# A change to a kernel

A Trainium2 kernel in raw Bass. Each change is traced through the code before it is run; then its result is given, and at the end why.

## The inputs

From the reference program:

~~~python
D_MODEL = 1024
BATCH = 1
SEQ = 1024
DEPTH = 2
N_META = 16
HEAD_DIM = 64
RWKV_HEADS = 8
RWKV_WIDTH = RWKV_HEADS * HEAD_DIM
DECAY_LORA = 64
ICLR_LORA = 64
GATE_LORA = 160
GN_EPS = 64e-5
MLA_HEADS = 8
QK_NOPE_DIM = 64
QK_ROPE_DIM = 32
V_HEAD_DIM = 64
Q_LORA_RANK = 256
KV_LORA_RANK = 256
ROPE_THETA = 10000.0
ATTN_BLOCK = 128
MLA_WIDTH = MLA_HEADS * V_HEAD_DIM
D_FF = 2816
CONV_WIDTH = 3
N_BRANCHES = 2
RWKV_COLS = 3 * RWKV_WIDTH + DECAY_LORA + ICLR_LORA + GATE_LORA
MLA_COLS = Q_LORA_RANK + KV_LORA_RANK + QK_ROPE_DIM
GATE_COLS = N_BRANCHES * D_MODEL
IN_COLS = RWKV_COLS + MLA_COLS + GATE_COLS
DEEPNORM_ALPHA = float((2 * DEPTH) ** 0.25)
DEEPNORM_BETA = float((8 * DEPTH) ** -0.25)
LN_EPS = 1e-5
RMS_EPS = 1e-6
kernel_name = "hybrid_rwkv7_mla_convffn_deepnorm"
~~~

The reference program's inputs, by name, type and shape:

~~~text
x: float32 [1, 1024, 1024]
meta_tokens: float32 [16, 1024]
ln_in_g: float32 [1024]
ln_in_b: float32 [1024]
w_in: float32 [2, 1024, 4416]
mu_shift: float32 [2, 1824]
w0: float32 [2, 512]
w_lora_up: float32 [2, 64, 512]
a0: float32 [2, 512]
a_lora_up: float32 [2, 64, 512]
g_lora_up: float32 [2, 160, 512]
k_k: float32 [2, 512]
k_a: float32 [2, 512]
r_k: float32 [2, 8, 64]
lnx_g: float32 [2, 512]
lnx_b: float32 [2, 512]
q_norm_g: float32 [2, 256]
w_uq: float32 [2, 256, 768]
kv_norm_g: float32 [2, 256]
w_uk: float32 [2, 256, 512]
w_uv: float32 [2, 256, 512]
w_proj_rwkv: float32 [2, 512, 1024]
w_proj_mla: float32 [2, 512, 1024]
w_out: float32 [2, 1024, 1024]
ln1_g: float32 [2, 1024]
ln1_b: float32 [2, 1024]
w_up: float32 [2, 1024, 5632]
conv_w: float32 [2, 3, 5632]
conv_b: float32 [2, 5632]
w_down: float32 [2, 2816, 1024]
ln2_g: float32 [2, 1024]
ln2_b: float32 [2, 1024]
~~~

## The kernel

This version passes the check below. Parts that the changes do not touch are left out, as marked.

~~~python
import itertools
import math
from contextlib import ExitStack
import concourse.bass as bass
from concourse import mybir
F32 = mybir.dt.float32
F32R = mybir.dt.float32r
ACT = mybir.ActivationFunctionType
ALU = mybir.AluOpType
AX = mybir.AxisListType
P = 128
DM = 1024
SEQ = 1024
META = 16
T = SEQ + META
# ... lines 16 to 18 left out
NW = 348
TP = NB * NW
CH = 104
NC = T // CH
HEADS = 8
BLK = 128
# ... lines 25 to 32 left out
HD = 64
RW = HEADS * HD
RT = RW // P
DECAY_LORA, ICLR_LORA, GATE_LORA = 64, 64, 160
G1 = GATE_LORA - P
# ... lines 38 to 40 left out
NOPE, ROPE = 64, 32
# ... lines 42 to 70 left out
    def __init__(self, sem, credit=0, step=1):
        self.sem, self.credit, self.step = sem, credit, step
    def of(self, n):
        return n * self.step + self.credit * self.step
    def give(self, eng):
        eng.sem_inc(self.sem, self.credit * self.step)
class Steps:
    def __init__(self, sem, names):
        self.sem, self.names, self.per, self.at = sem, list(names), len(names), 0
        assert len(set(self.names)) == self.per, self.names
    def give(self, eng):
        eng.sem_inc(self.sem, self.per)
    def did(self, ins, name):
        assert self.names[self.at] == name, (self.names[self.at], name)
        self.at = (self.at + 1) % self.per
        ins.then_inc(self.sem, 1)
    def of(self, i, name, back=0):
        value = i * self.per + (1 - back) * self.per + self.names.index(name) + 1
        assert not isinstance(value, int) or value > 0, (i, name, back)
        return value
class Phase:
    FIRST = 180
    LATE = 3
    def __init__(self, nc, *names):
        self.nc, self.names = nc, names
    def __enter__(self):
        self.stack = ExitStack()
        self.sems = [self.stack.enter_context(self.nc.semaphore(n, num=self.FIRST + i)) for i, n in enumerate(self.names)]
        self.block_cm = self.nc.Block()
        self.block = self.block_cm.__enter__()
        return self.block, self.sems
    def __exit__(self, *e):
        self.block_cm.__exit__(*e)
        nums = sorted(s.num for s in self.sems)
        assert nums == list(range(nums[0], nums[0] + len(nums)))
        self.nc.all_engine_barrier(sems_to_clear=range(nums[0], nums[-1] + 1))
        self.stack.close()
def build(nc, a, out):
    ds = bass.ds
    cursor = [0]
    def place(name, shape, dt, at):
        n = 4
        for s in shape[1:]:
            n *= s
        t = nc.alloc_sbuf_tensor_at(name, shape, dt, offset=at)
        cursor[0] = at + (n + 31) // 32 * 32
        return t
    def after(name, shape, dt=F32):
        return place(name, shape, dt, cursor[0])
    cursor[0] = 16512
# ... lines 121 to 123 left out
    w_at = cursor[0]
# ... lines 125 to 138 left out
    base = cursor[0]
# ... lines 140 to 163 left out
    def nrange(n):
        return slice(n * NW, (n + 1) * NW)
    def product(bank, kt, lhs_hi, lhs_lo, rhs_hi, rhs_lo, ready=None):
        last = None
# ... lines 168 to 191 left out
        for _ in range(n):
            nc.tensor.matmul(psum[0:CH, bank, 0:4 * CH], ident[0:CH, 0:CH], pair_mask[:, :], start=True, stop=True)
    def product32(bank, pairs):
        last = None
# ... lines 196 to 236 left out
    cursor[0] = base + 4 * (TP + 1) + 12
# ... lines 238 to 273 left out
    with Phase(nc, "const_loaded", "inv_loaded", "act_steps", "dve_steps", "pool_steps", "pe_tr", "pe_rows", "rows_loaded", "first0_in", "first1_in", "ident_in", "first_up", "diag_zero", "diag_in",
# ... lines 275 to 282 left out
        def _(sp):
# ... lines 284 to 292 left out
            for n in range(DEPTH):
# ... lines 294 to 306 left out
                sp.dma_start(vrow[n][0][14:15, ROPE:ROPE + G1], a["mu_shift"][n, 14 * P:RCOLS].rearrange("(a n) -> a n", a=1)).then_inc(rows_loaded, 16)
# ... lines 308 to 397 left out
        def _(pool):
            pools.give(pool)
            def split_first(u, slot):
                pool.wait_ge(first_in[u % 2], 16 * (u // 2 + 1))
                pools.did(nc.gpsimd.tensor_tensor(w_hi3[slot][:, :], w_raw[u % 2][:, :], consts[:, 4:5].broadcast_to([P, 1024]), ALU.mult), f"whi{u}")
                pool.wait_ge(pools.sem, pools.of(0, f"whi{u}"))
                pools.did(nc.gpsimd.tensor_tensor(w_lo3[slot][:, :], w_raw[u % 2][:, :], w_hi3[slot][:, :], ALU.subtract), f"wlo{u}")
            def low_first(u):
                pool.wait_ge(acts.sem, acts.of(0, f"whi{u}"))
                pools.did(nc.gpsimd.tensor_tensor(w_lo3[u][:, :], w_raw[u][:, :], w_hi3[u][:, :], ALU.subtract), f"wlo{u}")
            pool.wait_ge(dves.sem, dves.of(0, "const4"))
            low_first(0)
            for g, chunks in enumerate(in_groups):
                c0, n = chunks[0], len(chunks)
                for k in range(KD):
                    pool.wait_ge(acts.sem, acts.of(0, f"hi{g}_{k}"))
                    pools.did(nc.gpsimd.tensor_tensor(h_lo[:, k, c0 * CH:(c0 + n) * CH], hst[(g * KD + k) % 4][:, 0:n * CH],
                                                      h_hi[:, k, c0 * CH:(c0 + n) * CH], ALU.subtract), f"lo{g}_{k}")
                    if (g, k) == (0, 1):
                        low_first(1)
                if g == 0:
                    split_first(2, 2)
# ... lines 420 to 481 left out
    def landing(name, l, n):
        return landings.enter_context(nc.semaphore(f"{name}{l}", num=Phase.FIRST - 1 - Phase.LATE * l - n))
# ... lines 484 to 486 left out
    def layer(l):
        w_in_v = a["w_in"][l].rearrange("(k p) n -> p k n", p=P)
        vecs = vecs_of[l]
        cursor[0] = base
        gd1 = after("gd1", [P, TP + 1])
        gd0_at = cursor[0]
        gd0 = after("gd0", [P, TP])
        lora_x = after("lora_x", [P, TP])
        rwkv_base = cursor[0]
# ... lines 496 to 523 left out
        cursor[0] = qn_at
# ... lines 525 to 531 left out
        cursor[0] = pair_at
# ... lines 533 to 543 left out
        cursor[0] = early_at
# ... lines 545 to 555 left out
        with Phase(nc, "raw0_loaded", "raw1_loaded", "hi_done", "split", "used", "act_steps", "dve_steps", "pe_tile",
# ... lines 557 to 570 left out
            def _(sp):
# ... lines 572 to 606 left out
                for i in range(2):
                    sp.wait_ge(u_dves.sem, u_dves.of(0, f"rr{i}"))
                    for e in range(4):
                        sp.dma_start(q_d[4 * i + e, NOPE:QK, :], rot[0][e * ROPE:(e + 1) * ROPE, :]).then_inc(stored_r, 16)
# ... lines 611 to 636 left out
            def _(pool):
                for n in range(2):
                    nc.gpsimd.tensor_tensor(w_hi[n][:, :], w_raw[1 - n][:, :], consts[:, 4:5].broadcast_to([P, 1024]), ALU.mult).then_inc(hi_done, 1)
                    pool.wait_ge(hi_done, n + 1)
                    nc.gpsimd.tensor_tensor(w_lo[n][:, :], w_raw[1 - n][:, :], w_hi[n][:, :], ALU.subtract).then_inc(split, 1)
                nc.gpsimd.memset(nm[0][:, :, :].bitcast(F32), 0.0).then_inc(early_done, 1)
                pool.wait_ge(early_done, 1)
                pool.wait_ge(split, 2)
                pool.wait_ge(used, 3)
                pool.wait_ge(mla_w, 16 * 10)
                flat = "p k n -> p (k n)"
                for kind, i in split_order:
                    if kind == "w":
                        hi, raw, lo = (x[i][:, :, :].rearrange(flat) for x in (up_hi, up_w, up_lo))
                        width = LT * up_w[i].shape[2]
                        nc.gpsimd.tensor_tensor(hi, raw, consts[:, 4:5].broadcast_to([P, width]), ALU.mult).then_inc(up_high, 1)
                        pool.wait_ge(up_high, i + 1)
                        nc.gpsimd.tensor_tensor(lo, raw, hi, ALU.subtract).then_inc(up_low, 1)
                    else:
                        pool.wait_ge(lat_high, i + 1)
                        nc.gpsimd.tensor_tensor(lat_lo[:, i, :], latent[:, i, :], lat_hi[i // LT][:, i % LT, :], ALU.subtract).then_inc(up_low, 1)
                for e in range(2):
                    for x, (raw, hi) in enumerate(((k_raw0[e], k_hi0[e]), (q_raw0[e], q_hi0[e]))):
                        if e and x:
                            continue
                        pool.wait_ge(early_hi[e], 2)
                        nc.gpsimd.tensor_tensor((k_lo0, q_lo0)[x][e][:, :], raw[:, :], hi[0:QK, :], ALU.subtract).then_inc(early_lo, 1)
            @block.tensor
            def _(pe):
# ... lines 666 to 674 left out
                pe.wait_ge(acts.sem, acts.of(0, "sq0"))
                tile(2, 2)
                pe.wait_ge(acts.sem, acts.of(0, "sq1"))
                squares(3, 0)
                keep_warm(7, 2)
                pe.wait_ge(acts.sem, acts.of(0, "sq2"))
# ... lines 681 to 683 left out
                pe.wait_ge(acts.sem, acts.of(0, "sq3"))
# ... lines 685 to 687 left out
                for n, (kind, i) in enumerate(tiles):
                    if n == 0:
                        pe.wait_ge(acts.sem, acts.of(0, "gd1"))
# ... lines 691 to 731 left out
            def _(act):
# ... lines 733 to 744 left out
                def rms(t, n, name, bias):
                    act.wait_ge(pe_tile, n)
                    if n == 2:
                        act.wait_ge(dves.sem, dves.of(0, "n1"))
# ... lines 749 to 751 left out
                def high(n):
                    act.wait_ge(dves.sem, dves.of(0, f"n{n}"))
                    nc.scalar.activation(lat_hi[n // LT][:, n % LT, :], latent[:, n, :], ACT.Copy).then_inc(lat_high, 1)
# ... lines 755 to 774 left out
                for e in range(2):
                    act.wait_ge(pair_in[e], 32)
                    for dst, raw in ((q_hi0[e], q_raw0[e]), (k_hi0[e], k_raw0[e])):
                        nc.scalar.activation(dst[0:QK, :], raw[:, :], ACT.Copy).then_inc(early_hi[e], 1)
# ... lines 779 to 831 left out
        cursor[0] = rwkv_base
# ... lines 833 to 837 left out
        cursor[0] = ident_at + 512
# ... lines 839 to 845 left out
        cursor[0] = raw1_at + 4 * row_bytes
# ... lines 847 to 931 left out
        with Phase(nc, "pe_steps", "act_steps", "dve_steps", "pool_steps", "qk00_in", "qk01_in", "qk10_in", "qk11_in", "v0_in", "v1_in", "y0_out",
# ... lines 933 to 960 left out
            def _(sp):
# ... lines 962 to 969 left out
                def load_values(g):
                    if g >= 2:
                        sp.wait_ge(pes.sem, pes.of(0, f"O{PS * (g - 1) - 1}"))
                    cols = slice(g * P, (g + 1) * P)
                    full = (NKB - 1) * BLK
                    sp.dma_start(vh[g % 2][:, 0:NKB - 1, :], v_rows[0:full, cols].rearrange("(b p) d -> p b d", p=BLK)).then_inc(v_in[g % 2], 16)
                    sp.dma_start(vh[g % 2][0:T - full, NKB - 1, :], v_rows[full:T, cols]).then_inc(v_in[g % 2], 16)
# ... lines 977 to 984 left out
                for u in range(2):
                    sp.dma_start(kview(KD)(w_raw[u]), w_in_v[:, :, 3 * RW + u * P:3 * RW + (u + 1) * P]).then_inc(next_in, 16)
# ... lines 987 to 997 left out
            def _(pool):
# ... lines 999 to 1026 left out
                for n in range(NS):
# ... lines 1028 to 1030 left out
                    if quarter_at(n):
                        u, q = quarter_at(n)
                        cols = slice(256 * q, 256 * q + 256)
                        pool.wait_ge(next_in, 32)
                        nc.gpsimd.tensor_tensor(w_hi[u][:, cols], w_raw[u][:, cols], consts[:, 4:5].broadcast_to([P, 256]), ALU.mult).then_inc(next_hi, 1)
                        pool.wait_ge(next_hi, 4 * u + q + 1)
                        nc.gpsimd.tensor_tensor(w_lo[u][:, cols], w_raw[u][:, cols], w_hi[u][:, cols], ALU.subtract).then_inc(next_lo, 1)
# ... lines 1038 to 1042 left out
            def _(pe):
# ... lines 1044 to 1071 left out
                def scores(n, e):
# ... lines 1073 to 1082 left out
                    keys, cols = slice(c * BLK, c * BLK + kb), slice(q0, q0 + w)
# ... lines 1084 to 1139 left out
            def _(act):
# ... lines 1141 to 1160 left out
                for n in range(NS):
# ... lines 1162 to 1168 left out
                    if s in HALF_AT and g + 1 < RT:
# ... lines 1170 to 1173 left out
                        for h in range(2):
                            cols = slice(h * TP // 2, (h + 1) * TP // 2)
# ... lines 1176 to 1219 left out
        cursor[0] = rwkv_base
# ... lines 1221 to 1227 left out
        cursor[0] = rwkv_base
# ... lines 1229 to 1297 left out
            def _(pool):
                def weight_sums(k):
                    b = k % 2
                    a11, a21, a12, a22 = (wsum[b][:, q, :] for q in range(4))
                    pool.wait_ge(wsum_in[b], 64 * (k // 2 + 1))
                    sums.did(nc.gpsimd.tensor_tensor(a22, a21, a22, ALU.add), f"s1_{k}")
                    pool.wait_ge(sums.sem, sums.of(0, f"s1_{k}"))
                    sums.did(nc.gpsimd.tensor_tensor(a21, a11, a21, ALU.subtract), f"s3_{k}")
                    pool.wait_ge(sums.sem, sums.of(0, f"s3_{k}"))
                    sums.did(nc.gpsimd.tensor_tensor(a11, a22, a11, ALU.subtract), f"s2_{k}")
                    pool.wait_ge(sums.sem, sums.of(0, f"s2_{k}"))
                    sums.did(nc.gpsimd.tensor_tensor(a12, a12, a11, ALU.subtract), f"s4_{k}")
                used.give(pool)
                sums.give(pool)
                pool.sem_inc(hi_done.sem, 2)
                for u in range(nt):
                    split_unit(pool, u + 2, u % 2, u // 2 + 1, loaded, hi_done, split, (used.sem, used.of(u + 1)))
                    if u < KF:
                        weight_sums(u)
                pool.wait_ge(first_in[0], 16)
                pool.wait_ge(used.sem, used.of(nt + 1))
                split_next(pool, 0, first_hi, first_lo)
            @block.tensor
            def _(pe):
                def tile(u, s):
                    pe.wait_ge(split.sem, split.of(u + 1))
                    product(pset[s], KD, wtile(w_hi[s], KD), wtile(w_lo[s], KD), hk(h_hi), hk(h_lo)).then_inc(used.sem, 1)
                pe.sem_inc(used.sem, 1)
                tile(1, 1)
                with pe.Fori(0, nt // 2) as i:
                    for s in range(2):
                        pe.wait_ge(apre.sem, apre.of(0, ("raw_a", "raw_b")[s]))
                        pe.wait_ge(acts.sem, acts.of(i, f"raw{s}", 1))
                        tile(i * 2 + (2 + s), s)
                pe.wait_ge(lora_in, 32)
                pe.wait_ge(apre.sem, apre.of(0, "tanh"))
                for s in range(2):
                    rows = slice(s * DECAY_LORA, P if s else DECAY_LORA)
                    pe.wait_ge(acts.sem, acts.of(nt // 2 - 1, f"raw{s}"))
                    product32(pset[s], [(w_l[rows, :], lora_x[rows, :])]).then_inc(lora_up, 1)
                keep_warm(7, 3)
                pe.wait_ge(lora_up, 2)
            @block.scalar
            def _(act):
                apre.give(act)
                acts.give(act)
                for s in range(2):
                    outs[s].give(act)
                for s in range(2):
                    act.wait_ge(used.sem, used.of(s + 1))
                    act.wait_ge(dpre.sem, dpre.of(0, "pad1"))
                    apre.did(nc.scalar.activation(chunks3(raw_p[s][:, 1:TP + 1]), pset[s], ACT.Copy), ("raw_a", "raw_b")[s])
                act.wait_ge(dpre.sem, dpre.of(0, "m_c"))
                apre.did(nc.scalar.activation(lora_x[0:DECAY_LORA, :], lora_x[0:DECAY_LORA, :], ACT.Tanh), "tanh")
                apre.did(nc.scalar.activation(gd0[:, :], gd0[:, :], ACT.Sigmoid), "sg0")
                apre.did(nc.scalar.activation(gd1[ROPE:ROPE + G1, 1:TP + 1], gd1[ROPE:ROPE + G1, 1:TP + 1], ACT.Sigmoid), "sg1")
                with act.Fori(0, nt // 2) as i:
                    for s in range(2):
                        act.wait_ge(used.sem, used.of(i * 2 + (3 + s)))
                        act.wait_ge(dves.sem, dves.of(i, f"m{s}", 1))
                        acts.did(nc.scalar.activation(chunks3(raw_p[s][:, 1:TP + 1]), pset[s], ACT.Copy), f"raw{s}")
                        act.wait_ge(dves.sem, dves.of(i, f"m{s}"))
                        act.dma_start(rkv_d[i * 2 + s], mixed_p[s][:, :]).then_inc(outs[s].sem, 16)
                act.wait_ge(outs[0].sem, outs[0].of(nt // 2))
            @block.vector
            def _(dve):
                dpre.give(dve)
                dves.give(dve)
                def shift(raw, d, dst, m, rows, names, me, d_done):
                    me.did(nc.vector.tensor_tensor(d[rows, :], raw[rows, 0:TP], raw[rows, 1:TP + 1], ALU.subtract), names[0])
                    dve.wait_ge(me.sem, d_done)
                    me.did(nc.vector.scalar_tensor_tensor(dst, d[rows, :], m, raw[rows, 1:TP + 1], ALU.mult, ALU.add), names[1])
                for s in range(2):
                    dpre.did(nc.vector.memset(raw_p[s][:, 0:1], 0.0), f"pad{s}")
                for s, dst in enumerate((lora_x, gd0)):
                    n = "ab"[s]
                    dve.wait_ge(apre.sem, apre.of(0, "raw_" + n))
                    shift(raw_p[s], diff[s], dst[:, :], vecs[:, 12 + s:13 + s], slice(0, P), ("d_" + n, "m_" + n), dpre, dpre.of(0, "d_" + n))
                rows = slice(ROPE, ROPE + G1)
                shift(gd1, diff2, gd1[rows, 1:TP + 1], vecs[rows, 14:15], rows, ("d_c", "m_c"), dpre, dpre.of(0, "d_c"))
                dve.wait_ge(dpre.sem, dpre.of(0, "m_c"))
                with dve.Fori(0, nt // 2) as i:
                    for s in range(2):
                        dve.wait_ge(dves.sem, dves.of(i, f"m{s}", 1))
                        dves.did(nc.vector.tensor_copy(mu[s][:, :], vecs[:, ds(i * 2 + s, 1)]), f"mu{s}")
                        dve.wait_ge(acts.sem, acts.of(i, f"raw{s}"))
                        dve.wait_ge(outs[s].sem, outs[s].of(i))
                        shift(raw_p[s], diff[s], mixed_p[s][:, :], mu[s][:, :], slice(0, P), (f"d{s}", f"m{s}"), dves, dves.of(i, f"d{s}"))
        cursor[0] = gate_end
        gst = [after(f"gst{i}", [P, TP]) for i in range(2)]
        rest_at = cursor[0]
        cursor[0] = rwkv_base
# ... lines 1390 to 1394 left out
        cursor[0] = rest_at
# ... lines 1396 to 1432 left out
        with Phase(nc, "raw0_loaded", "raw1_loaded", "pe_steps", "act_steps", "dve_steps",
# ... lines 1434 to 1630 left out
            def _(dve):
                dves.give(dve)
                nc.vector.memset(mid[:, NC:NC + 1], 0.0).then_inc(mid_pad, 1)
# ... lines 1634 to 1716 left out
        cursor[0] = rwkv_base
        cursor[0] = chunks_end
# ... lines 1719 to 1723 left out
        assert cursor[0] <= 229344 - 4 * RT * NC, cursor[0]
        cursor[0] = w_at
# ... lines 1726 to 1731 left out
        assert cursor[0] <= w_end, cursor[0]
# ... lines 1733 to 1736 left out
        def at_stage(k):
            return [c if 0 <= c < NC else None for c in (k, k + 1, k + 2)]
        pe_n, act_n, dve_n = [], [], []
        for k in range(-2, NC):
# ... lines 1741 to 1743 left out
            pe_n += only(s, "R#") + only(n, "Y#_0") + only(s, "U#") + only(f, "A#_0", "A#_1") + only(n, "X#", "XT#_0")
            pe_n += only(s, "H#") + only(f, "A#_2", "A#_3") + only(n, "Y#_1") + only(s, "O#") + only(f, "A#_4", "A#_5")
            pe_n += only(n, "XT#_1") + only(f, "tr#_0", "tr#_1", "tr#_2", "A#_6", "A#_7", "tr#_3")
# ... lines 1747 to 1754 stand in the diff
            B_AT, B_Y0, B_Y1, B_X, B_XT, B_S0, B_S1 = 0, 2, 3, 4, 5, 6, 7
            TRB = (2, 4, 3, 2)
            @block.sync
            def _(sp):
                for c in range(2):
                    sp.sem_inc(chunk_in[c], 32)
                def chunk(c):
                    if c >= 3:
                        sp.wait_ge(pes.sem, pes.of(0, f"O{c - 3}"))
                    sp.dma_start(pc[c % 3][:, :, :], prep_d[c]).then_inc(chunk_in[c % 3], 16)
                    sp.dma_start(vc[c % 3][:, :, :], rkv_d[2 * RT:3 * RT, :, c * CH:(c + 1) * CH].rearrange("j p t -> p j t")).then_inc(chunk_in[c % 3], 16)
                for c in range(NC):
                    if c >= 2:
                        chunk(c)
                        sp.wait_ge(dves.sem, dves.of(0, f"xte{c - 2}"))
# ... lines 1770 to 1775 stand in the diff
                pes.give(pe)
                def in_halves(bank, cols, lhs, rhs_, start=True, stop=True, shared=False):
                    for rows in (slice(0, HD), slice(HD, CH)):
                        last = mm(psum[rows, bank, cols], lhs[:, rows], rhs_, start=start, stop=stop, skip_group_check=shared)
                    return last
                def wide(h):
                    return slice(h * SB2, (h + 1) * SB2)
                def transposes(c, j):
# ... lines 1784 to 1786 left out
                    if c == 0 and j == 0:
                        pe.wait_ge(centre_done, 1)
# ... lines 1789 to 1792 left out
                def pairs(c, j):
# ... lines 1794 to 1796 left out
                    for e in range(2):
# ... lines 1798 to 1801 left out
                        rows = slice(e * HD, (e + 1) * HD)
# ... lines 1803 to 1833 left out
                def right_sides(c):
                    pe.wait_ge(acts.sem, acts.of(0, f"tok{c}_{RT - 1}"))
                    pe.wait_ge(dves.sem, dves.of(0, f"am{c}_{HEADS - 1}"))
                    if c >= 1:
                        pe.wait_ge(dves.sem, dves.of(0, f"h{c - 1}b1"))
# ... lines 1839 to 1853 left out
                def state_terms(c):
# ... lines 1855 to 1860 left out
                    for j in range(RT):
                        for e in range(2):
                            rows, cols = slice(e * HD, (e + 1) * HD), slice(j * P + e * HD, j * P + (e + 1) * HD)
                            mm(psum[rows, B_S0, cols], t_[:, j, 2 * P + e * HD:2 * P + (e + 1) * HD], t_[:, j, rows], start=(j == 0), stop=False, skip_group_check=True)
                    for j in range(RT):
                        for e in range(2):
                            rows, cols = slice(e * HD, (e + 1) * HD), slice(j * P + e * HD, j * P + (e + 1) * HD)
# ... lines 1868 to 1879 left out
                for k in range(-2, NC):
                    s, n, f = at_stage(k)
                    if k == -1:
                        keep_warm(7, 2)
                        pe.wait_ge(zeros, NZERO)
# ... lines 1885 to 1913 left out
            def _(act):
                acts.give(act)
                for k in range(-2, NC):
                    s, n, f = at_stage(k)
                    if s is not None:
                        act.wait_ge(pes.sem, pes.of(0, f"R{s}"))
                        acts.did(nc.scalar.activation(rhs[:, :, :].rearrange("p h d -> p (h d)"), psum[0:CH, B_S0, :], ACT.Copy), f"rhs{s}")
                        act.wait_ge(pes.sem, pes.of(0, f"U{s}"))
# ... lines 1922 to 1927 stand in the diff
                            acts.did(nc.scalar.activation(tokc[f % 2][:, j, :], psum[0:CH, TRB[j], 0:3 * P], ACT.Copy), f"tok{f}_{j}")
            @block.vector
            def _(dve):
                tt = nc.vector.tensor_tensor
                dves.give(dve)
                nc.vector.scalar_tensor_tensor(centre[:, :], head_ones[:, :], -1.0 / HD, ident[:, :], ALU.mult, ALU.add).then_inc(centre_done, 1)
# ... lines 1934 to 1945 left out
                def wide(bank, rows=CH):
                    return psum[0:rows, bank, 0:HEADS * SB2]
# ... lines 1948 to 1972 left out
                def state_update(c):
                    dve.wait_ge(pes.sem, pes.of(0, f"H{c}"))
                    new = psum[:, B_S0, :].rearrange("p (j d) -> p j d", j=RT)
                    for e in range(2):
                        rows, cols = slice(e * HD, (e + 1) * HD), slice(e * HD, (e + 1) * HD)
                        dves.did(tt(st_bd[rows, :, cols], st_bd[rows, :, cols], new[rows, :, cols], ALU.add), f"h{c}a{e}")
                    for e in range(2):
                        rows, cols = slice(e * HD, (e + 1) * HD), slice(e * HD, (e + 1) * HD)
                        mine(f"h{c}a{e}")
                        dves.did(tt(st_bd[rows, :, cols], st_bd[rows, :, cols], decay[rows, :, c:c + 1].broadcast_to([HD, RT, HD]), ALU.mult), f"h{c}b{e}")
                for k in range(-2, NC):
# ... lines 1984 to 1988 left out
                    if k == -2:
                        nc.vector.memset(ym0[:, :, :], 0.0).then_inc(zeros, 1)
                        nc.vector.memset(st_bd[:, :, :], 0.0).then_inc(zeros, 1)
                        nc.vector.memset(y[:, :, T:TP], 0.0).then_inc(zeros, 1)
                        dve.wait_ge(zeros, NZERO)
# ... lines 1994 to 2005 left out
                    if f is not None:
# ... lines 2007 to 2009 left out
                        if f >= 2:
                            dve.wait_ge(pes.sem, pes.of(0, f"U{f - 2}"))
# ... lines 2012 to 2026 stand in the diff
        bon_in = place("bon_in", [P, RT, TP], F32, mid_at)
        grs = place("grs", [P, RT, TP], F32, mid_at + 4 * RT * TP)
        x_hi = place("x_hi", [P, RT, TP], F32R, TOP)
        x_lo = place("x_lo", [P, RT, TP], F32R, TOP + 4 * RT * TP)
        x_raw = place("x_raw", [P, RT, TP], F32, TOP + 4 * RT * TP)
        cursor[0] = low_at
# ... lines 2033 to 2039 stand in the diff
        low_row = [low_at + ROW * i for i in range(3)]
        tot = place("tot", [P, TP], F32, low_row[2])
# ... lines 2042 to 2045 left out
        cursor[0] = low_row[2] + ROW
        ab = after("ab", [P, KD])
        db = after("db", [P, MF])
        assert cursor[0] <= TOP, (cursor[0], TOP)
        NCONV = 2
        BACK_FIRST, BACK_LAST = (0, 4), (1, 5, 2, 6, 3, 7)
# ... lines 2052 to 2054 left out
        piece_hi_w = place("piece_hi_w", [P, 7, WP], F32R, mid_at)
        piece_lo_w = place("piece_lo_w", [P, 7, WP], F32R, mid_at + 7 * 4 * WP)
        acc_row = mid_at + 14 * 4 * WP
        assert acc_row + ROW <= low_at
        raw_g = place("raw_g", [P, 2, WP], F32, w_at)
        raw_v = place("raw_v", [P, 2, WP], F32, w_at + 4096)
        sum1, sum2, sum4 = (place(f"sum{n}", [P, WP], F32, w_at + 8192 + 2048 * i) for i, n in enumerate((1, 2, 4)))
        w_row = [w_at + 14336 + ROW * i for i in range(2)]
        assert w_row[1] + ROW <= w_end
# ... lines 2064 to 2066 left out
        t_at = {1: (base + TB, base), 2: (base + 2 * TB + 64 + TB, base + 2 * TB + 64), 3: (TOP, TOP + TB), 4: (TOP + 3 * TB, TOP + 2 * TB)}
        assert t_at[2][0] + TB <= mid_at and t_at[4][0] + 2 * ROW <= 229344 and t_at[1][0] + 2 * ROW <= t_at[2][1]
# ... lines 2069 to 2102 left out
        ring_d, _ = pieces("ring_d", 2, TOP + KF * PAIR)
        assert TOP + KF * PAIR + 4 * PAIR <= 229344
        ring_e, _ = pieces("ring_e", 1, low_row[1])
# ... lines 2106 to 2116 left out
        cursor[0] = lsq_end
# ... lines 2118 to 2121 left out
        cursor[0] = lsq_end
# ... lines 2123 to 2126 left out
        class ShiftedNorm:
            def __init__(self, sems, more, g_col, b_col, mean_bank, var_bank):
                self.pe = Steps(sems[0], ["C0", "C1", "C2", "mean", "sums", "var"])
                self.act = Steps(sems[1], [f"cc{b}" for b in range(NB)] + [f"sq{k}" for k in range(KD)] + ["dd", "ln", "rs"] + [f"hi{k}" for k in range(KD)] + more)
# ... lines 2131 to 2138 left out
                self.dve = Steps(sems[2], dve)
# ... lines 2140 to 2233 left out
        class HalfNorm:
            def __init__(self, sems, g_col, b_col, final):
                self.pe = Steps(sems[0], ["e_mean", "e_var", "C", "mean", "sums", "var"])
# ... lines 2237 to 2244 left out
                self.act = Steps(sems[1], act)
# ... lines 2246 to 2259 left out
                self.dve = Steps(sems[2], dve)
# ... lines 2261 to 2597 left out
        with Phase(nc, "m_raw0_loaded", "m_raw1_loaded", "m_hi_done", "m_split", "m_used", "o_steps", "n1_pe", "n1_act", "n1_dve",
                   "raw0_loaded", "raw1_loaded", "hi_done", "split", "early_in", "pe_steps", "act_steps", "dve_steps", "pads", "x_rest_in",
                   "n2_pe", "n2_act", "n2_dve", "next0_in", "next1_in", "next_hi", "next_lo", "ab_done", "pe_down", "dve_down",
                   "g_pe", "g_act", "g_dve", "g_all_in", "y_rest_in", "gate0_in", "gate1_in", "x0_in", "h_summed", "x1_in", "m1_steps", "m_rounded", "next_up", "first_sum", "turned", "stored",
# ... lines 2602 to 2605 left out
            outs = Steps(sm[5], ["r0", "t0", "r1", "t1"])
            n1 = ShiftedNorm(sm[6:9], [f"acc{k}" for k in BACK_FIRST + BACK_LAST], V_L1G, V_L1B, pset[1], pset[0])
            loaded, hi_done, split = (Count(sm[9], 0, 16), Count(sm[10], 0, 16)), Count(sm[11]), Count(sm[12], 2)
            early_in = sm[13]
            pes, acts, dves = Steps(sm[14], pe_n), Steps(sm[15], act_n), Steps(sm[16], dve_n)
# ... lines 2611 to 2614 left out
            pdn, ddn = Steps(sm[27], pdn_n), Steps(sm[28], ddn_n)
            f_out, early_split = sm[45:47], sm[47]
            slot_in, slot_hi, slot_lo = sm[48:51], Steps(sm[51], [f"w{u}" for u in range(NU)]), Steps(sm[52], [f"w{u}" for u in range(NU)])
            p_hi, p_sum, p_lo = Steps(sm[53], piece_n), Steps(sm[54], sum_n), Steps(sm[55], piece_n)
            ring_in, x_q_in, y_q_in, z_q_in = sm[56:58], sm[58], sm[59], sm[60:62]
            eva, evd, ssum = Steps(sm[62], eva_n), Steps(sm[63], evd_n), Steps(sm[64], ssum_n)
            w_his, w_los = Steps(sm[65], wpiece_n), Steps(sm[66], wpiece_n[:7] + [f"t4_{k}" for k in range(MF)] + wpiece_n[7:])
            tsum, this, tlos = Steps(sm[67], tsum_n), Steps(sm[68], thi_n), Steps(sm[69], tlo_n)
# ... lines 2623 to 2631 stand in the diff
            x_in, h_summed = (sm[36], sm[38], sm[75]), sm[37]
            m1s = Steps(sm[39], ["m0", "z0", "lo0", "m1", "z1", "lo1"])
            def x_landed(k):
# ... lines 2635 to 2665 left out
            def _(sp):
# ... lines 2667 to 2675 left out
                    unit(s, s, RT, w_ml_v[:, :, s * P:(s + 1) * P])
                for k in (2, 3):
                    sp.dma_start(x_raw[:, k, :], ymla_d[k]).then_inc(x_in[2], 16)
# ... lines 2679 to 2686 stand in the diff
                for s in range(2):
                    unit(KD + s, s, RT, w_rw_v[:, :, s * P:(s + 1) * P])
                for s in range(2):
                    gate_row(0, s, 0, (gd.sem, gd.of(0, f"z{KD - 2 + s}")))
# ... lines 2691 to 2736 left out
                for k in range(KD):
                    sp.wait_ge(n1.dve.sem, n1.dve.of(0, f"n{k}"))
# ... lines 2739 to 2810 left out
            def _(pool):
# ... lines 2812 to 2833 left out
                pool.wait_ge(n1.dve.sem, n1.dve.of(0, f"d{KD - 1}"))
# ... lines 2835 to 2855 left out
            def _(pe):
# ... lines 2857 to 2864 left out
                    pes.did(product(pset[0], KD, wtile(early_hi, KD), wtile(early_lo, KD), hk(h_hi), hk(h_lo)), "g1")
# ... lines 2866 to 2926 left out
                def high_ready(k):
                    pe.wait_ge(n1.act.sem, n1.act.of(0, f"hi{k}"))
                def low_ready(k):
                    pe.wait_ge(n1.dve.sem, n1.dve.of(0, f"lo{k}"))
                def variance(j):
                    if j >= 2:
                        pe.wait_ge(ga.sem, ga.of(0, f"ln{j - 2}"))
                    pe.wait_ge(ga.sem, ga.of(0, f"sq{j}"))
# ... lines 2935 to 2948 stand in the diff
                    pe.wait_ge(*free)
                    product(pset[1 - s], kt, wtile(w_hi[s], kt), wtile(w_lo[s], kt), hk(x_hi_), hk(x_lo_), ready).then_inc(m_used.sem, 1)
                def y_ready(k):
                    pe.wait_ge(gd.sem, gd.of(0, f"lo{k}"))
                def m_ready(k):
                    pe.wait_ge(m1s.sem, m1s.of(k // 2, f"lo{k % 2}"))
                def x_ready(k):
                    pe.wait_ge(gd.sem, gd.of(0, f"xl{k}"))
                for j in range(RT):
                    variance(j)
                for k in range(KD):
                    free = (ga.sem, ga.of(0, f"ln{k + 2}")) if k < 2 else (gd.sem, gd.of(0, f"z{k - 2}"))
# ... lines 2961 to 2963 left out
                for s in range(2):
                    merged(KD + s, s, RT, y_hi, y_lo, (gd.sem, gd.of(0, f"z{KD - 2 + s}")), y_ready if s == 0 else None)
# ... lines 2966 to 2970 left out
                n1.pe.give(pe)
                def shift_inside(k):
                    if k == 0:
                        pe.wait_ge(outs.sem, outs.of((SHIFT - 1) // 2, f"t{(SHIFT - 1) % 2}"))
                        shift_pe(pe, n1, 0)
                        shift_pe(pe, n1, 1)
                    if k == 3:
                        pe.wait_ge(n1.act.sem, n1.act.of(0, "cc0"))
# ... lines 2979 to 3008 left out
            def _(act):
                acts.give(act)
                ga.give(act)
                def square(j):
                    ga.did(nc.scalar.activation(grs[:, j, :], y[:, j, :], ACT.Square), f"sq{j}")
                def log(j):
                    act.wait_ge(gp.sem, gp.of(0, f"S{j}"))
                    ga.did(nc.scalar.activation(chunks3(grs[:, j, :]), pset[1 - j % 2], ACT.Ln, bias=EPS_GN, scale=1.0 / HD), f"ln{j}")
                def x_high(k):
                    act.wait_ge(*x_landed(k))
                    ga.did(nc.scalar.activation(x_hi[:, k, :], x_raw[:, k, :], ACT.Copy), f"xh{k}")
# ... lines 3020 to 3023 left out
                square(3)
                log(1)
                x_high(1)
# ... lines 3027 to 3032 stand in the diff
                for j in range(RT):
                    act.wait_ge(gd.sem, gd.of(0, f"g{NB * j + NB - 1}"))
                    ga.did(nc.scalar.activation(y_hi[:, j, :], gt[j % 2][:, :], ACT.Copy), f"hi{j}")
                act.wait_ge(gd.sem, gd.of(0, f"lo{RT - 1}"))
                with act.Fori(0, HALF) as i:
                    for s in range(2):
                        act.wait_ge(m1s.sem, m1s.of(i, f"z{s}"))
                        nc.scalar.activation(m_hi[:, ds(i * 2 + s, 1), :].rearrange("p o t -> p (o t)"), mt[:, :], ACT.Copy).then_inc(m_rounded, 1)
                n1.act.give(act)
                shifted_act(act, n1)
                nc.scalar.activation(ab[:, :], vecs[:, V_L1B:V_L1B + KD], ACT.Copy, scale=ALPHA).then_inc(ab_done, 1)
                act.wait_ge(ab_done, 1)
                def carried(part):
                    act.wait_ge(acc_in[part], 16 * len((BACK_FIRST, BACK_LAST)[part]))
                    for k in (BACK_FIRST, BACK_LAST)[part]:
                        n1.act.did(nc.scalar.activation(acc[:, k, :], acc[:, k, :], ACT.Identity, bias=ab[:, k:k + 1], scale=ALPHA), f"acc{k}")
# ... lines 3049 to 3057 left out
                def taken(p, x_):
                    bank = pset["gv".index(x_)]
# ... lines 3060 to 3064 left out
                def region_free(act):
                    act.wait_ge(tsum.sem, tsum.of(0, f"4_{MF - 1}"))
                    act.wait_ge(acc_out, 16 * KD)
                    act.wait_ge(n1.dve.sem, n1.dve.of(0, f"lo{KD - 1}"))
# ... lines 3069 to 3180 left out
                def next_high(s):
                    act.wait_ge(next_in[s], 16)
                    act.wait_ge(pdn.sem, pdn.of(0, done_name(2, 2)))
                    nc.scalar.activation(w_hi[s][:, :], w_raw[s][:, :], ACT.Copy).then_inc(next_hi, 1)
# ... lines 3185 to 3195 left out
                if l + 1 < DEPTH:
                    act.wait_ge(next_in[0], 32)
                    act.wait_ge(pdn.sem, pdn.of(0, done_name(*down_units[-1][1:])))
                    nc.scalar.activation(w_hi3[2][:, :], w_raw[0][:, :], ACT.Copy).then_inc(next_hi, 1)
                tail_act(act, n2, turned)
            @block.vector
            def _(dve):
# ... lines 3203 to 3209 left out
                gd.give(dve)
                one = lambda ap: ap.rearrange("p o t -> p (o t)")
                def mine(name):
                    dve.wait_ge(gd.sem, gd.of(0, name))
                def x_high(k):
                    dve.wait_ge(*x_landed(k))
                    gd.did(nc.vector.tensor_copy(x_hi[:, k, :], x_raw[:, k, :]), f"xh{k}")
                def x_low(k):
                    if k % 2:
                        dve.wait_ge(ga.sem, ga.of(0, f"xh{k}"))
                    else:
                        mine(f"xh{k}")
                    gd.did(nc.vector.tensor_tensor(x_lo[:, k, :], x_raw[:, k, :], x_hi[:, k, :], ALU.subtract), f"xl{k}")
                def attended(k):
# ... lines 3224 to 3226 left out
                    gd.did(nc.vector.tensor_tensor(chunks3(z[:, k, :]), pset[1 - k % 2], chunks3(gbuf[k % 2][:, :]), ALU.mult), f"z{k}")
                def normalised(j):
                    t = gt[j % 2]
                    if j >= 2:
                        mine(f"lo{j - 2}")
                    dve.wait_ge(ga.sem, ga.of(0, f"rs{j}"))
# ... lines 3233 to 3239 stand in the diff
                    for m in (2 * q, 2 * q + 1):
                        j, n = divmod(m, NB)
                        mine(f"b{j}")
                        part = gt[j % 2][:, nrange(n)]
                        gd.did(nc.vector.tensor_tensor(part, part, psum[:, 6 + m % 2, 0:NW], ALU.mult), f"g{m}")
                def low(j):
                    dve.wait_ge(ga.sem, ga.of(0, f"hi{j}"))
                    gd.did(nc.vector.tensor_tensor(y_lo[:, j, :], gt[j % 2][:, :], y_hi[:, j, :], ALU.subtract), f"lo{j}")
                x_high(0)
                x_low(0)
                x_high(2)
# ... lines 3251 to 3256 stand in the diff
                gated(0)
                normalised(1)
                attended(2)
# ... lines 3260 to 3276 left out
                with dve.Fori(0, HALF) as i:
                    for s in range(2):
# ... lines 3279 to 3282 left out
                        m1s.did(nc.vector.tensor_tensor(chunks3(mt[:, :]), pset[1 - s], chunks3(gbuf[s][:, :]), ALU.mult), f"m{s}")
# ... lines 3284 to 3292 left out
                for k in range(KD):
# ... lines 3294 to 3301 left out
                    if k == SHIFT:
                        dve.wait_ge(n1.pe.sem, n1.pe.of(0, f"C{NB - 1}"))
# ... lines 3304 to 3378 left out
                def block_sum(p, name):
                    uv0, uv1, ug1 = (two(row(p, x_)[:, 2 + c * TD:2 + (c + 1) * TD]) for x_, c in (("uv", 0), ("uv", 1), ("ug", 1)))
                    bank, other, out, after_ = {"U2": (2, uv0, uv0, "P6"), "R5": (4, uv0, uv1, "P5"), "C22": (6, uv1, uv1, "P7"),
# ... lines 3382 to 3407 left out
                def down_taken(u):
# ... lines 3409 to 3412 left out
                    else:
                        dve.wait_ge(n1.act.sem, n1.act.of(0, f"acc{j + MF}"))
# ... lines 3415 to 3428 left out
                dve.wait_ge(pes.sem, pes.of(0, "g0"))
# ... lines 3430 to 3485 left out
    nc.all_engine_barrier(sems_to_clear=range(Phase.FIRST - Phase.LATE * DEPTH, Phase.FIRST))
# ... lines 3487 to 3530 left out
~~~

## The check

Each version is built for the chip and then run in the instruction-level simulator with its race detector on. The run must end, and the outputs must be finite and agree with the reference within bounds. A version can fail by a data race, a semaphore race, a deadlock, NaN or inf, wrong values, a read of memory that it has not written, or a refusal by the build. The simulator fills memory that was never written with NaN and refuses most reads of bytes that still belong to an earlier tile.

## Change 1, to the kernel above

~~~diff
--- before.py
+++ after.py
@@ -1747,8 +1747,12 @@
             act_n += only(s, "rhs#", "un#", "y#") + only(f, "tok#_0", "tok#_1", "tok#_2", "tok#_3")
             dve_n += only(n, "ym#_0") + only(f, "am#_0", "am#_1") + only(n, "x#", "xt#_0") + only(f, "am#_2", "am#_3") + only(s, "h#a0", "h#a1", "h#b0", "h#b1")
             dve_n += only(n, "ym#_1") + only(f, "am#_4", "am#_5") + only(n, "xt#_1") + only(f, "xe#", "am#_6", "am#_7", "xte#")
-        with Phase(nc, "pe_steps", "act_steps", "dve_steps", "chunk0_in", "chunk1_in", "chunk2_in", "inv0_in", "inv1_in", "zeros", "centre_done") as (block, sm):
-            centre_done = sm[9]
+        G1R = slice(ROPE, ROPE + G1)
+        g0_hi = place("g0_hi", [P, TP], F32R, rwkv_base - (4 * TP + 31) // 32 * 32)
+        g0_lo = place("g0_lo", [P, TP], F32R, gd0_at)
+        g96 = place("g96", [P, TP + 1], F32R, base)
+        with Phase(nc, "pe_steps", "act_steps", "dve_steps", "chunk0_in", "chunk1_in", "chunk2_in", "inv0_in", "inv1_in", "zeros", "centre_done", "gate_high", "gate_low", "gate_moved") as (block, sm):
+            centre_done, gate_high, gate_low, gate_moved = sm[9:13]
             pes, acts, dves = Steps(sm[0], pe_n), Steps(sm[1], act_n), Steps(sm[2], dve_n)
             chunk_in, inv_in, zeros = sm[3:6], sm[6:8], sm[8]
             NZERO = 3
@@ -1770,6 +1774,17 @@
                     for m in range(2):
                         for b in range(NBL):
                             sp.dma_start(xc[c % 2][b * SB:(b + 1) * SB, m, :, :], inv_d[m, b, c].rearrange("h i s -> i h s")).then_inc(inv_in[c % 2], 16)
+                    if c == 4:
+                        sp.wait_ge(gate_low, 1)
+                        for n in (0, 2):
+                            sp.dma_start(g96[n * G1:(n + 1) * G1, 1:TP + 1].bitcast(F32), g0_hi[G1R, :].bitcast(F32)).then_inc(gate_moved, 16)
+                sp.wait_ge(gate_moved, 32)
+            @block.gpsimd
+            def _(pool):
+                pool.wait_ge(gate_high, 1)
+                nc.gpsimd.tensor_tensor(g96[G1R, 1:TP + 1], gd1[G1R, 1:TP + 1], g0_hi[G1R, :], ALU.subtract).then_inc(gate_low, 1)
+                pool.wait_ge(gate_high, 2)
+                nc.gpsimd.tensor_tensor(g0_lo[:, :], gd0[:, :], g0_hi[:, :], ALU.subtract).then_inc(gate_low, 1)
             @block.tensor
             def _(pe):
                 mm = nc.tensor.matmul
@@ -1922,6 +1937,11 @@
                         acts.did(nc.scalar.activation(un[:, :, :].rearrange("p h d -> p (h d)"), psum[0:CH, B_S1, :], ACT.Copy, scale=-1.0), f"un{s}")
                         act.wait_ge(pes.sem, pes.of(0, f"O{s}"))
                         acts.did(nc.scalar.activation(y[:, :, s * CH:(s + 1) * CH], psum[:, B_S1, 0:RT * CH].rearrange("p (j t) -> p j t", j=RT), ACT.Copy), f"y{s}")
+                    if k == 0:
+                        nc.scalar.activation(g0_hi[G1R, :], gd1[G1R, 1:TP + 1], ACT.Copy).then_inc(gate_high, 1)
+                    if k == NC - 2:
+                        act.wait_ge(gate_moved, 32)
+                        nc.scalar.activation(g0_hi[:, :], gd0[:, :], ACT.Copy).then_inc(gate_high, 1)
                     if f is not None:
                         for j in range(RT):
                             act.wait_ge(pes.sem, pes.of(0, f"tr{f}_{j}"))
@@ -2012,15 +2032,21 @@
                         spread(f, 1, xt)
         TOP = 229344 - 4 * KD * TP
         cursor[0] = rwkv_base + (4 * RT * TP + 31) // 32 * 32
-        wg0 = after("wg0", [P, RW])
-        wg1 = after("wg1", [P, RW])
-        wg_end = cursor[0]
-        grows = slice(ROPE, ROPE + G1)
+        gt1 = after("gt1", [P, TP])
+        gt_end = cursor[0]
+        slot_bytes = 4 * 1024
+        half_at = [w_at + n * slot_bytes + 2 * 1024 for n in range(6)]
+        wg_raw = place("wg_raw", [P, RW], F32, half_at[0])
+        w96_raw = place("w96_raw", [P, RW], F32, half_at[1])
+        wg_hi = place("wg_hi", [P, RW], F32R, half_at[2])
+        wg_lo = place("wg_lo", [P, RW], F32R, half_at[3])
+        w96 = place("w96", [P, RW], F32R, half_at[4])
+        g_rows = slice(0, 3 * G1)
         z = place("z", [P, KD, TP], F32, low_tiles_at)
         h_sum = place("h_sum", [P, KD, TP], F32, 16512)
         m_lo = place("m_lo", [P, KD, TP], F32R, base)
+        cursor[0] = max(cursor[0], gt_end)
         mid_at = cursor[0]
-        assert wg_end <= mid_at
         y_hi = after("y_hi", [P, RT, TP], F32R)
         y_lo = after("y_lo", [P, RT, TP], F32R)
         low_at = cursor[0]
@@ -2033,7 +2059,7 @@
         gbuf = [after(f"gbuf{i}", [P, TP]) for i in range(2)]
         mt = after("mt", [P, TP])
         assert cursor[0] <= TOP, (cursor[0], TOP)
-        gt = [mt, place("gt1", [P, TP], F32, rwkv_base - (4 * TP + 31) // 32 * 32)]
+        gt = [mt, gt1]
         m_hi = place("m_hi", [P, KD, TP], F32R, TOP)
         acc = place("acc", [P, KD, TP], F32, mid_at)
         ROW = (4 * (TP + 2) + 31) // 32 * 32
@@ -2623,9 +2649,9 @@
             raw_g_in, raw_v_in, acc_out, acc_in = sm[70], sm[71], sm[72], sm[73:75]
             NQ = RT * NB // 2
             gp = Steps(sm[29], [f"S{j}" for j in range(RT)] + [f"q{q}" for q in range(NQ)])
-            ga = Steps(sm[30], ["sq0", "sq1", "sq2", "ln0", "sq3", "ln1", "xh1", "ln2", "ln3", "xh3"]
+            ga = Steps(sm[30], ["sq0", "sq1", "sq2", "ln0", "sq3", "ln1", "xh1", "ln2", "ln3", "xh3", "wg", "w96"]
                        + [f"rs{j}" for j in range(RT)] + [f"hi{j}" for j in range(RT)])
-            gd = Steps(sm[31], ["xh0", "xl0", "xh2", "xl1", "xl2", "xl3", "z0", "n0", "b0", "z1", "g0", "g1", "n1", "b1",
+            gd = Steps(sm[31], ["xh0", "xl0", "xh2", "xl1", "xl2", "xl3", "wg", "w96", "z0", "n0", "b0", "z1", "g0", "g1", "n1", "b1",
                                 "z2", "g2", "g3", "lo0", "n2", "b2", "z3", "g4", "g5", "lo1", "n3", "b3",
                                 "z4", "g6", "g7", "z5", "g8", "g9", "lo2", "z6", "g10", "g11", "lo3", "z7"])
             g_all_in, y_rest_in, gate_in = sm[32], sm[33], sm[34:36]
@@ -2679,8 +2705,9 @@
                 for s in range(2):
                     gate_row(0, s, 1, None)
                 sp.dma_start(bon_in[:, :, :], bonus_d.rearrange("j p t -> p j t")).then_inc(g_all_in, 16)
-                sp.dma_start(wg0[:, :], a["g_lora_up"][l, 0:P, :]).then_inc(g_all_in, 16)
-                sp.dma_start(wg1[grows, :], a["g_lora_up"][l, P:GATE_LORA, :]).then_inc(g_all_in, 16)
+                sp.dma_start(wg_raw[:, :], a["g_lora_up"][l, 0:P, :]).then_inc(g_all_in, 16)
+                for n in range(3):
+                    sp.dma_start(w96_raw[n * G1:(n + 1) * G1, :], a["g_lora_up"][l, P:GATE_LORA, :]).then_inc(g_all_in, 16)
                 for k in range(2, KD):
                     unit(k, k % 2, RT, w_ml_v[:, :, k * P:(k + 1) * P])
                     gate_row(k // 2, k % 2, 1, (gd.sem, gd.of(0, f"z{k - 2}")))
@@ -2935,14 +2962,17 @@
                     gp.did(product32(pset[1 - j % 2], [(head_ones[:, :], grs[:, j, :])]), f"S{j}")
                 def gate_chunks(q):
                     if q == 0:
-                        pe.wait_ge(g_all_in, 48)
+                        pe.wait_ge(gd.sem, gd.of(0, "w96"))
                     else:
                         pe.wait_ge(gd.sem, gd.of(0, f"g{2 * q - 1}"))
                     for m in (2 * q, 2 * q + 1):
                         j, n = divmod(m, NB)
                         bank = psum[:, 6 + m % 2, 0:NW]
-                        nc.tensor.matmul(bank, wg0[:, j * P:(j + 1) * P], gd0[:, nrange(n)], start=True, stop=False)
-                        last = nc.tensor.matmul(bank, wg1[grows, j * P:(j + 1) * P], gd1[grows, 1 + n * NW:1 + (n + 1) * NW], start=False, stop=True)
+                        cols = slice(j * P, (j + 1) * P)
+                        nc.tensor.matmul(bank, wg_hi[:, cols], g0_hi[:, nrange(n)], start=True, stop=False)
+                        nc.tensor.matmul(bank, wg_hi[:, cols], g0_lo[:, nrange(n)], start=False, stop=False)
+                        nc.tensor.matmul(bank, wg_lo[:, cols], g0_hi[:, nrange(n)], start=False, stop=False)
+                        last = nc.tensor.matmul(bank, w96[g_rows, cols], g96[g_rows, 1 + n * NW:1 + (n + 1) * NW], start=False, stop=True)
                     gp.did(last, f"q{q}")
                 def merged(u, s, kt, x_hi_, x_lo_, free, ready=None):
                     pe.wait_ge(m_split.sem, m_split.of(u + 1))
@@ -3027,6 +3057,9 @@
                 log(2)
                 log(3)
                 x_high(3)
+                act.wait_ge(g_all_in, 80)
+                ga.did(nc.scalar.activation(wg_hi[:, :], wg_raw[:, :], ACT.Copy), "wg")
+                ga.did(nc.scalar.activation(w96[g_rows, :], w96_raw[g_rows, :], ACT.Copy), "w96")
                 for j in range(RT):
                     act.wait_ge(ga.sem, ga.of(0, f"ln{j}"))
                     ga.did(nc.scalar.activation(grs[:, j, :], grs[:, j, :], ACT.Exp, scale=-0.5), f"rs{j}")
@@ -3233,7 +3266,7 @@
                     gd.did(stt(t[:, :], y[:, j, :], vecs[:, V_LG + j:V_LG + j + 1], grs[:, j, :], ALU.mult, ALU.mult), f"n{j}")
                     mine(f"n{j}")
                     if j == 0:
-                        dve.wait_ge(g_all_in, 48)
+                        dve.wait_ge(g_all_in, 80)
                     gd.did(stt(t[:, :], t[:, :], vecs[:, V_LB + j:V_LB + j + 1], bon_in[:, j, :], ALU.add, ALU.add), f"b{j}")
                 def gated(q):
                     dve.wait_ge(gp.sem, gp.of(0, f"q{q}"))
@@ -3251,6 +3284,10 @@
                 x_low(1)
                 x_low(2)
                 x_low(3)
+                dve.wait_ge(ga.sem, ga.of(0, "w96"))
+                gd.did(nc.vector.tensor_tensor(wg_lo[:, :], wg_raw[:, :], wg_hi[:, :], ALU.subtract), "wg")
+                third = slice(2 * G1, 3 * G1)
+                gd.did(nc.vector.tensor_tensor(w96[third, :], w96_raw[third, :], w96[third, :], ALU.subtract), "w96")
                 attended(0)
                 normalised(0)
                 attended(1)
~~~

### Trace

1. The hunks in order:
- 1747: adds `g0_hi` (end of the low region), `g0_lo` (at `gd0_at`) and `g96` (at `base`), plus three semaphores, so `sm[9:13]`.
- 1770: SP copies `g0_hi[G1R]` to `g96` rows 0:32 and 64:96, and Pool makes two low parts.
- 1922: ACT writes `g0_hi` at `k == 0` and `k == NC - 2`.
- 2012: `wg0`/`wg1` go, `gt1` takes their place, and five weight tiles go into slot halves. `mid_at` becomes a max.
- 2033: `gt` uses the new `gt1`.
- 2623: `ga` and `gd` each get "wg" and "w96".
- 2679: `g_all_in` now gets 5 DMAs.
- 2935: PE uses four matmuls per chunk on banks 6/7.
- 3027, 3233, 3251: ACT roundings, a wait of 80, and DVE subtractions.

2. Addresses of the low region. The pads of 4, a row of 348 and three chunks give TP = 1044. A `[P, TP]` row is 4176 bytes, padded to 4192, and `gd1` is 4180 bytes, also padded to 4192. So `gd1` is at base, `gd0` at base+4192, `lora_x` at base+8384 and `rwkv_base` at base+12576. `g0_hi` starts at `rwkv_base` - 4192, which is exactly `lora_x`. `g0_lo` is exactly `gd0`, and `g96` is exactly `gd1`. Is `lora_x` dead in the chunk phase? Its printed readers are ACT's `tanh` and the lora products of an earlier phase, and a barrier lies between. Other uses of that space are in omitted lines. The printed lines show no conflict.

3. The gate handshake, with NC = 1040/104 = 10.
- At k=0 ACT copies `gd1` rows 32:64 into `g0_hi` rows 32:64, and `gate_high` becomes 1.
- Pool waits for 1 and writes `g96[G1R]` from `gd1` and `g0_hi`. This is in place over the same bytes at the same element positions, and `gate_low` becomes 1.
- At c=4 SP waits for `gate_low` 1 and sends two DMAs, taking `gate_moved` to 32. They read `g0_hi` rows 32:64, which ACT wrote before Pool's wait. They write rows 0:32 and 64:96, which Pool does not touch.
- At k=8 ACT waits for 32, then overwrites all of `g0_hi`, and `gate_high` becomes 2.
- Pool then writes `g0_lo` over `gd0`, after ACT's read of `gd0`.

Every pair of accesses is ordered by a completion increment.

4. Can a wait be met by the wrong increment? `gate_high` 2 comes only after `gate_moved` 32, hence after `gate_low` 1. The second `gate_low` comes after SP's wait has been passed. `gate_moved` is read only at its full 32, the sum of both DMAs. The Trainium skill's DMA page says only the full count means landed, and each wait here asks for it. No confusion arises.

5. Can SP at c=4 block ACT at k=0? SP has already issued chunks 2 to 4 and waited for `xte2`. Chunk 4 needs `O1`. ACT's k=0 copy sits before the `tok2` copies and waits for nothing new. ACT at k=8 needs `gate_moved`, whose DMAs depend only on k=0 work. `c == 4` comes well before the last SP trip. No cycle.

6. The second Pool increment of `gate_low` has no waiter inside the phase. Is `g0_lo` finished before PE reads it in the next phase? The phase exit runs the Block exit and `all_engine_barrier(sems_to_clear=...)`. The last `h9b1` of DVE, with an increment on a cleared semaphore, also ends with only this exit behind it. The `g0_lo` write and `h9b1` both rely on the exit waiting for completion. The ordering therefore rests on the same exit, whose implementation is not printed.

7. Semaphores. The names list now holds 13, and `sm[9:13]` unpacks four into four names: `centre_done` and three new ones. The numbers stay contiguous, 180 to 192.

8. Contents of the 96-row product. `g96` rows are hi, lo, hi. `w96` after ACT is round(w) in all 96 rows, and DVE turns rows 64:96 into w - round(w). The sum is hi·w_hi + lo·w_hi + hi·w_lo. The main part adds `wg_hi·g0_hi`, `wg_hi·g0_lo` and `wg_lo·g0_hi`. That matches the three-term split used elsewhere. `g0_hi` rows 32:64 are overwritten with `gd0` values only after the move. Columns 1..1044 of `g96` are all written, and PE reads 1+n·348 up to 1045. No unwritten read.

9. Legality. ACT, Pool and DVE partition starts are 0, 32 or 64. The two DVE inputs of each new subtraction start in the same quadrant (0 and 0, 64 and 64). Pool touches only SBUF. The moving width is 348, under one bank, and start is set only on the first of the four matmuls. Both sides of the DMA are bitcast to F32, so there is no cast on the SP queue.

10. Step lists. ACT emits xh3, wg, w96, rs0 and the list says the same. DVE emits xl3, wg, w96, z0 and the list agrees. `g_all_in`: 16 (bon) + 16 (wg) + 48 (w96) = 80, and both waits ask for 80. PE's wait on gd "w96" covers `wg_lo` and, through DVE's wait on ga "w96", both ACT roundings.

11. Does the new ACT wait create a cycle? The DMAs follow `gate_row(0, s, 1, None)` and the x loads, which need nothing of rs0 or z0. "w96" of ACT needs ln3, which needs S3. PE runs all of `variance(j)` before `merged`, and S3 waits for ln1 and sq3. Closed.

12. The slot halves. Each tile is 512·4 = 2048 bytes at offset 2048 of a 4096-byte slot, so it ends exactly at the slot's end. MLA and RWKV units have RT = 4 k-tiles, 512 columns, the first half only. Could a later full KD unit land on `wg_raw` too soon? Unit KD+0 waits for `y_ready`, i.e. after lo0..lo3 and g11. The splits of the last m units need `m_used` of units past it, so a later reload through these slots follows all gate reads. The `early_hi` position is not printed.

13. Space. y ends at base+12576+16704 = base+29280. `gt1` ends at base+33472 and `m_lo` at base+33408. So `mid_at` rises by 64 bytes. `acc_row + ROW <= low_at` is relative and unchanged. `cursor[0] <= TOP` tightens by 64, and base is not printed, so its total cannot be formed.

14. `gt1` overlaps `m_lo[:, 7]`. Its last readers are ACT hi3 and DVE lo3, and ACT waits for lo3 before its Fori. DVE writes that `m_lo` row in the last Fori trip, after lo3 and after `m_rounded` work. `g0_hi`, `g0_lo` and `g96` lie under `m_lo[0..2]`, written after g11. This also closes.

15. Forecast: no fault is found in the printed lines. The riskiest access is the overwrite of `g0_hi` at k=8, closed by `act.wait_ge(gate_moved, 32)`. The remaining doubt is the omitted placements and the 64-byte growth. A pass is expected.

Verdict before the run: it passes the check (chance of passing: 80 in 100).

### Result

The version passed the check. It also gave the right result on a Trainium2 chip.

## Why change 1 passed

A near version read memory that it had not written, or went out of bounds:

~~~text
RuntimeError: Attempt to read data for sbuf tensor g96_7688 (id: 181) accessed memory that's potentially conflicting with
  - gd1_819 (line 115, 
~~~

From that version to this one:

~~~diff
--- before.py
+++ after.py
@@ -1778,5 +1778,5 @@
                         sp.wait_ge(gate_low, 1)
                         for n in (0, 2):
-                            sp.dma_start(gd1[n * G1:(n + 1) * G1, 1:TP + 1], g0_hi[G1R, :].bitcast(F32)).then_inc(gate_moved, 16)
+                            sp.dma_start(g96[n * G1:(n + 1) * G1, 1:TP + 1].bitcast(F32), g0_hi[G1R, :].bitcast(F32)).then_inc(gate_moved, 16)
                 sp.wait_ge(gate_moved, 32)
             @block.gpsimd
~~~

The place where this could most easily have broken is the aliased destination of the gate move. `gd1` and `g96` are two names for the same bytes: both start at `base`, and both have `TP + 1` four-byte columns. Pool writes only `g96[G1R, 1:TP + 1]`, rows 32 to 63. PE later reads `g96[g_rows, ...]`, rows 0 to 95. The other 64 rows must therefore be written as `g96`, and the line `sp.dma_start(g96[n * G1:(n + 1) * G1, 1:TP + 1].bitcast(F32), ...)` does so for n = 0 and 2.

The near version sent the same values to `gd1[n * G1:(n + 1) * G1, 1:TP + 1]`, and the simulator refused a read of `g96_7688` that conflicts with `gd1_819`. The reader is likely the fourth matmul of `gate_chunks`; the message does not name it. The deciding rule comes from the check and the message: bytes count as belonging to the tile under whose name they were last written. By the printed addresses, a chip would find the same bytes at the same place. The near version on the chip is not run.

Order holds too. SP waits for `gate_low` 1 before the move, and ACT waits for `gate_moved` 32 before it overwrites `g0_hi`. Pool writes `g0_lo` over `gd0` only after `gate_high` 2.

The trace in hindsight. The forecast was right. Step 3's handshake and step 8's row contents carry it, but the ownership by name that broke the near version is never argued: step 2 finds "`g96`, is exactly `gd1`" and stops at liveness. Step 5 is false in "depend only on k=0 work": SP reaches the move after `chunk(4)`, which waits for `O1`, a k=1 product; k=8 is still later. Step 14 is false in "under `m_lo[0..2]`": three rows end at base+12528 and `g0_hi` ends at base+12560, so `m_lo[3]` is touched too. Steps 2, 6, 12 and 13 lean on code that is not printed: other use of `lora_x`, the implementation of the Block exit and `all_engine_barrier`, slot reloads and space. The pass settles these for this build and these inputs.

To carry over. When a change gives existing bytes a second tile name, check that every row and column read under the new name was also written under it, DMA destinations included.
